# A change to a kernel

A Trainium2 kernel in raw Bass. Each change is traced through the code before it is run; then its result is given, and at the end why.

## The inputs

From the reference program:

~~~python
D_MODEL = 1024
BATCH = 1
SEQ = 256
DEPTH = 2
N_MIXERS = 2
CONV_WIDTH = 3
HEAD_DIM = 64
N_Q_HEADS = D_MODEL // HEAD_DIM
N_KV_HEADS = 4
GROUP = N_Q_HEADS // N_KV_HEADS
WINDOW = 128
BLOCK = 128
D_FF = ((8 * D_MODEL // 3 + 255) // 256) * 256
QKV_WIDTH = (N_Q_HEADS + 2 * N_KV_HEADS) * HEAD_DIM
N_CONV_LAYERS = (DEPTH + 1) // 2
N_ATTN_LAYERS = DEPTH // 2
EPS = 1e-6
A_Q_HEADS = 8
A_KV_HEADS = 2
A_BLOCK = 128
ROPE_THETA = 10000.0
B_HEADS = 8
GRID_W = 64
NA_MAX_KH = 8
NA_KW = 16
NA_QBLOCK_W = 16
NA_SPAN_W = 2 * NA_KW
A_Q_DIM = A_Q_HEADS * HEAD_DIM
A_KV_DIM = A_KV_HEADS * HEAD_DIM
B_DIM = B_HEADS * HEAD_DIM
ATTN_IN = A_Q_DIM + 2 * A_KV_DIM + 3 * B_DIM
ATTN_OUT = A_Q_DIM + B_DIM
SSM_D_INNER = 2 * D_MODEL
SSM_HEAD_DIM = 64
SSM_HEADS = SSM_D_INNER // SSM_HEAD_DIM
SSM_GROUPS = 8
SSM_STATE = 128
SSM_CONV = 5
SSM_CHUNK = 128
SSM_CONV_DIM = SSM_D_INNER + 2 * SSM_GROUPS * SSM_STATE
SSM_IN = SSM_D_INNER + SSM_CONV_DIM + 2 * SSM_HEADS
LN_EPS = 1e-5
def setup_inputs(seed=0):
    out = dict(first_inputs(seed))
    for name, value in second_inputs(seed + 1).items():
        if name != "x":
            out[name + "_2"] = value
    return out
def setup_inputs(seed=0):
    import zlib
    import numpy as np
    out = dict(_drawn_inputs(seed))
    spreads = {}
    factors = {'attn_q_gain': 4.981,
     'attn_k_gain': 4.91,
     'attn_sinks': 24.669,
     'attn_sink_2': 56.764,
     'attn_rpb_2': 6.652,
     'ssm_conv_b_2': 5.511,
     'ssm_D_2': 6.99,
     'ssm_norm_w_2': 3.208}
    for name, (base, spread) in spreads.items():
        noise = np.random.default_rng([zlib.crc32(name.encode()), seed]).standard_normal(out[name].shape)
        drawn = base * np.exp(spread * noise) if base else spread * noise
        out[name] = __import__('jax').numpy.asarray(drawn.astype(out[name].dtype))
    for name, factor in factors.items():
        out[name] = (out[name] * factor).astype(out[name].dtype)
    return out
~~~

## The kernel

This version passes the check below. Parts that the changes do not touch are left out, as marked.

~~~python
import math
from contextlib import ExitStack
import numpy as np
import concourse.bass as bass
from concourse import mybir
F32 = mybir.dt.float32
F32R = mybir.dt.float32r
ALU = mybir.AluOpType
ACT = mybir.ActivationFunctionType
AX = mybir.AxisListType.X
P = 128
T = 256
MT = T // P
D = 1024
KT = D // P
SLOTS = 3
CHUNK = 2048
WIDE = CHUNK // KT
EPS = 1e-6
LN_EPS = 1e-5
HD = 64
# ... lines 22 to 34 left out
CONV, FFN0, SWA, FFN1, NA, MLP0, SSM, MLP1 = 0, 16, 49, 59, 92, 105, 137, 170
# ... lines 36 to 38 left out
    def up(self, *key):
        self.n += 1
        assert self.at.setdefault(key, self.n) == self.n, key
        return self.sem, 1
    def __call__(self, *key):
        return self.sem, self.at[key] if self.known else 1
class Tally:
# ... lines 46 to 52 stand in the diff
def f32(ap):
    return ap.bitcast(F32)
def build(nc, A):
    ctx = ExitStack()
    with ctx:
        def sem(name):
            return ctx.enter_context(nc.semaphore(name))
        signals = []
        def signal(name):
            signals.append(Signal(sem(name)))
            return signals[-1]
        at = [(nc.sbuf_base + 31) // 32 * 32]
        def place(name, shape, dtype=F32, offset=None):
            if offset is None:
# ... lines 67 to 70 left out
        whi = [place(f"whi{s}", [P, CHUNK], F32R)[0] for s in range(SLOTS)]
        wlo = [place(f"wlo{s}", [P, CHUNK], F32R)[0] for s in range(SLOTS)]
        x, _ = place("x", [P, MT, D])
        h, h_at = place("h", [P, MT, D])
# ... lines 75 to 84 left out
        lnrow, lnrow_at = place("lnrow", [P, 2, D])
        zero, zero_at = place("zero", [P, 256], F32R)
        shared = at[0]
        ps = ctx.enter_context(nc.psum_tensor("ps", [P, 8, 512], F32))
# ... lines 89 to 130 left out
        def scratch(n):
            small_at[0] += n
            return small[:, small_at[0] - n:small_at[0]]
# ... lines 134 to 136 left out
        def bank2(b):
            return ps[:, b, :].rearrange("p (a n) -> p a n", a=2)
        def w8(t):
            return t[:, :].rearrange("p (k n) -> p k n", k=KT)
        def w2(t):
            return t[:, :].rearrange("p (k n) -> p k n", k=2)
        def column(name, k):
            return params[:, PAR[name] + k:PAR[name] + k + 1]
        PIECES = {"conv": 4, "ffn0": 2, "swa": 4, "ffn1": 2, "na": 4, "mlp0": 2, "ssm": 4, "mlp1": 2}
        RMS, LN = ("conv", "ffn0", "swa"), ("na", "mlp0", "ssm", "mlp1")
        stats = {}
        for name, pieces in PIECES.items():
            if name in RMS:
# ... lines 150 to 159 stand in the diff
        head_total, head_mean, head_rms = ([scratch(MT * 4) for _ in range(5)] for _ in range(3))
        negated = scratch(24)
        rows_of = {st: [scratch(4 * 6) for _ in range(2)] for st in ("swa", "na")}
        rate = scratch(64)
        totals = scratch(16)
        pair_mean, pair_rms = ([scratch(4) for _ in range(4)] for _ in range(2))
        raw_landed = [sem(f"raw_landed{s}") for s in range(SLOTS)]
        const_landed = [sem(f"const_landed{n}") for n in range(6)]
        X_IN, IDENT_IN, PARAMS_IN, TABLE_IN, ROWS_IN = (0, 1), 2, 3, 4, 5
# ... lines 169 to 171 left out
        multiplied, part, turned = signal("multiplied"), signal("part_multiplied"), signal("acts_turned")
        heads_turned, scored, probs_turned, mixed = (signal(n) for n in ("heads_turned", "scored", "probs_turned", "mixed"))
        dt_turned, xs_turned, bordered = (signal(n) for n in ("dt_turned", "xs_turned", "bordered"))
        gram, cum_summed, crossed, inner, y_turned = (signal(n) for n in ("gram", "cum_summed", "crossed", "inner", "y_turned"))
        parts_turned = signal("parts_turned")
        rounded, squared, act_hi = (signal(n) for n in ("chunk_rounded", "squared", "act_hi"))
        low_copied, mix_hi, silu, hid_hi = (signal(n) for n in ("low_copied", "mix_hi", "silu", "hid_hi"))
        copied, head_squared, qk_hi, exped = (signal(n) for n in ("qkv_copied", "head_squared", "qk_hi", "exped"))
        probs_copied, out_hi, dt_act = (signal(n) for n in ("probs_copied", "out_hi", "dt_act"))
        windowed, conved, z_gated, xs_copied = (signal(n) for n in ("windowed", "conved", "z_gated", "xs_copied"))
        edged, decayed, y_squared, y_hi = (signal(n) for n in ("edged", "decayed", "y_squared", "y_hi"))
        gram_copied, masks_made, cols_made = (signal(n) for n in ("gram_copied", "masks_made", "cols_made"))
        split, added, stat, summed, scaled = (signal(n) for n in ("chunk_split", "added", "stat", "summed", "scaled"))
        joined = signal("joined")
        act_lo, u_made, tap, conv_gated, mix_lo = (signal(n) for n in ("act_lo", "u_made", "tap", "conv_gated", "mix_lo"))
        prod, hid_lo, head_summed, head_normed, qk_lo = (
            signal(n) for n in ("prod", "hid_lo", "head_summed", "head_normed", "qk_lo"))
        biased, weigh_step, topped, normed, out_lo = (signal(n) for n in ("biased", "weigh_step", "topped", "normed", "out_lo"))
        near_biased, rope_step, roped, dt_step = (signal(n) for n in ("near_biased", "rope_step", "roped", "dt_step"))
        ssm_tap, edge_scaled, parts_step, rows_made = (signal(n) for n in ("ssm_tap", "edge_scaled", "parts_step", "rows_made"))
        decays_added, made, carry, summed_y, y_lo = (signal(n) for n in ("decays_added", "made", "carry", "summed_y", "y_lo"))
        averaged, centred = signal("averaged"), signal("centred")
        eps_set = signal("eps_set")
        zeroed, halved, mean_made, rms_made = (signal(n) for n in ("zeroed", "halved", "mean_made", "rms_made"))
        cleared, sinks_negated, bias_made, edges_cleared = (
            signal(n) for n in ("u_cleared", "sinks_negated", "bias_made", "edges_cleared"))
        xdec_made, skip_made, y_gated, y_scaled = (
            signal(n) for n in ("xdec_made", "skip_made", "y_gated", "y_scaled"))
        def down_behind(t, last):
            return last - 2 if t == last else t - 1 if 0 < t < last - 1 else None
        def ffn_up(c0, t, q):
            return c0 + q if t == 0 else c0 + 2 + 3 * (t - 1) + q - (t == D_FF // 256 - 1)
        def ffn_down(c0, t):
# ... lines 205 to 212 left out
        def ssm_out(half, n):
            return SSM + 25 + 4 * half + n
        def swa_group(n):
            m, g = divmod(n, 4)
            return dict(m=m, nk=m + 1, g=g, q=2 * g, k=lambda u: g, v=lambda u: D + 256 + g * HD, out=2 * g,
# ... lines 218 to 245 left out
        def turn_place(half, k):
            if half == 0:
                return (TOP, 1, 2)[k % 3], 0
            return ((2, 0), (2, T), (TOP, 0), (TOP, T), (4, 0), (5, 0), (6, 0), (7, 0))[k]
        def turned_with(half, k):
            return k | 1 if half == 1 and k < 4 else k
# ... lines 252 to 256 left out
            bank = n if n < 2 else ((2, 3), (0, 1))[n - 2][m]
            return ps[:, bank, m * T:(m + 1) * T]
        def turn_bank(m, j):
            return ps[:, ACC + 2 * m + j, :]
        def conv_tile(G, j):
            return (4 * G, 4 * G + 2, 16 + 2 * G, 24 + 2 * G)[j]
        def conv_dest(G, j):
            return (xs_t[:, G % 2, 0:2, :], xs_t[:, G % 2, 2:4, :], bc_t[:, 0:2, :], bc_t[:, 2:4, :])[j]
# ... lines 265 to 273 stand in the diff
                    e.dma_start(dst, src).then_inc(raw_landed[c % SLOTS], 16)
            def columns(c, w, first):
                a_, b_ = w8(raw[c % SLOTS]), w.rearrange("(k p) n -> p k n", p=P)[:, :, first:first + WIDE]
                load(c, [(a_[:, 0:4, :], b_[:, 0:4, :]), (a_[:, 4:8, :], b_[:, 4:8, :])])
            def down(c, w, t):
                a_ = w2(raw[c % SLOTS])
                load(c, [(a_[:, k, :], w[t * 2 * P + k * P:t * 2 * P + (k + 1) * P, :]) for k in range(2)])
# ... lines 281 to 285 left out
            def ffn(c0, layer):
                w, wd = A["ffn_w_gate_up"][layer], A["ffn_w_down"][layer]
                for t in range(D_FF // 256):
# ... lines 289 to 291 left out
                    if d is not None:
# ... lines 293 to 295 left out
            def mlp(c0, layer):
                w, wd = A["mlp_w1_2"][layer], A["mlp_w2_2"][layer]
                for t in range(D_FF2 // 256):
                    columns(mlp_up(c0, t), w, t * WIDE)
                    d = down_behind(t, D_FF2 // 256 - 1)
                    if d is not None:
# ... lines 302 to 304 left out
            for j in range(4):
                for n, off in enumerate((0, 2 * D, D)):
                    columns(CONV + 3 * j + n, A["conv_w_in"][0], j * WIDE + off)
            for n in range(4):
                columns(CONV + 12 + n, A["conv_w_out"][0], n * WIDE)
# ... lines 310 to 333 left out
            for m in range(MT):
                for j in range(2):
                    e.wait_ge(*scaled(8, m, j))
                    e.dma_start(A["out"][0, m * P:(m + 1) * P, 512 * j:512 * j + 512], x[:, m, 512 * j:512 * j + 512]).then_inc(out_landed, 16)
# ... lines 338 to 340 left out
        def pe_program(e):
            free = {}
            def take(b):
                if b in free:
                    e.wait_ge(*free.pop(b))
# ... lines 346 to 348 left out
            def feature_products(s, ks=range(KT), fs=range(2)):
                hi, lo = w8(whi[s]), w8(wlo[s])
                for f in fs:
                    out, cols = ps[:, s, f * T:(f + 1) * T], slice(f * P, (f + 1) * P)
# ... lines 353 to 357 left out
            def wide_high(s, b, ks=range(KT), m=0, opens=True, fs=(0, 1)):
                hi, tile = w8(whi[s]), slice(m * P, (m + 1) * P)
                for f in fs:
                    out = ps[:, b + f, :].rearrange("p (a n) -> p a n", a=2)[:, :, tile]
                    for k in ks:
                        last = e.matmul(out, hi[:, k, f * P:(f + 1) * P], act[:, :, k, tile], start=k == 0 and opens, stop=False,
                                        skip_group_check=True)
                return last
            def wide_low(s, b, fs=(0, 1)):
                lo = w8(wlo[s])
                for f in fs:
                    for k in range(KT):
                        last = e.matmul(ps[:, b + f, 0:T], lo[:, k, f * P:(f + 1) * P], act[:, 0, k, :], start=False,
                                        stop=k == KT - 1, skip_group_check=True)
                return last
            def wide_products(s, b, ks=range(KT)):
                hi, lo = w8(whi[s]), w8(wlo[s])
                for f in range(2):
                    cols = slice(f * P, (f + 1) * P)
                    for k in ks:
                        e.matmul(ps[:, b + f, :].rearrange("p (a n) -> p a n", a=2), hi[:, k, cols], act[:, :, k, :],
                                 start=k == 0, stop=False, skip_group_check=True)
                        last = e.matmul(ps[:, b + f, 0:T], lo[:, k, cols], act[:, 0, k, :], start=False, stop=k == KT - 1,
                                        skip_group_check=True)
                return last
            def token_products(s, xhi, xlo, place_of, m, ks=range(KT), opens=True, passes=(0, 1, 2)):
                hi, lo = w8(whi[s]), w8(wlo[s])
                out = place_of(m)
                for k in ks:
                    xh, xl = (v[:, k, m * P:(m + 1) * P] for v in (xhi, xlo))
                    for n, (x_, w_) in enumerate(((xh, hi), (xh, lo), (xl, hi))):
                        if n in passes:
                            last = e.matmul(out, x_, w_[:, k, :], start=opens and k == n == 0, stop=k == KT - 1 and n == passes[-1],
                                            skip_group_check=True)
                return last
            def bank_of(s):
                return lambda m: ps[:, s, m * T:(m + 1) * T]
            def feature_chunk(c):
                s = c % SLOTS
# ... lines 397 to 415 stand in the diff
                e.wait_ge(*split(c))
                token_products(s, acthi, actlo, bank_of(s), 0)
# ... lines 418 to 431 stand in the diff
                    if n == 4:
                        e.wait_ge(*added("ffn1", m, j))
                    else:
                        e.wait_ge(*scaled(n, m, j))
                    for k in range(4):
                        last = e.transpose(turn_bank(m, j)[:, k * P:(k + 1) * P], src[:, m, (4 * j + k) * P:(4 * j + k + 1) * P], ident)
                    last.then_inc(*turned.up(n, m, j))
            def first_wide_chunks(n, c):
                for i in range(2):
                    take(2 * i)
                    take(2 * i + 1)
                    e.wait_ge(*rounded(c + i))
                    if i == 0:
                        for j in range(2):
                            e.wait_ge(*act_lo(n, 0, j))
# ... lines 447 to 453 left out
                for i in range(2):
                    for j in range(2):
                        if i == 0:
                            e.wait_ge(*act_lo(n, 1, j))
                        wide_high((c + i) % SLOTS, 2 * i, range(4 * j, 4 * j + 4), m=1, opens=False)
                    e.wait_ge(*split(c + i))
                    wide_low((c + i) % SLOTS, 2 * i).then_inc(*multiplied.up(c + i))
                    free[2 * i] = free[2 * i + 1] = joined(c + i)
            def first_token_chunks(n, c):
                s, s2 = c % SLOTS, (c + 1) % SLOTS
                take(s)
                e.wait_ge(*split(c))
                for j in range(2):
                    e.wait_ge(*act_lo(n, 0, j))
# ... lines 468 to 471 left out
                e.wait_ge(*rounded(c + 1))
# ... lines 473 to 476 left out
                for j in range(2):
                    e.wait_ge(*act_lo(n, 1, j))
                    last = token_products(s, acthi, actlo, bank_of(s), 1, range(4 * j, 4 * j + 4), opens=False)
                last.then_inc(*multiplied.up(c))
                e.wait_ge(*split(c + 1))
                token_products(s2, acthi, actlo, bank_of(s2), 0, passes=(1,), opens=False)
                token_products(s2, acthi, actlo, bank_of(s2), 1, opens=False).then_inc(*multiplied.up(c + 1))
            def project(st, c0, n_norm, piece_ready):
                for n in range(D // WIDE):
# ... lines 486 to 493 left out
                    e.wait_ge(*split(c))
                    if n == 0:
# ... lines 496 to 499 left out
                        last.then_inc(*multiplied.up(c))
                    elif n == 1:
                        token_products(s, mixhi, mixlo, place_of, 0)
                        token_products(s, mixhi, mixlo, place_of, 1, opens=False).then_inc(*multiplied.up(c))
                    else:
                        token_products(s, mixhi, mixlo, place_of, 0).then_inc(*part.up(st, 0, n))
                for n in (2, 3):
# ... lines 507 to 512 left out
                    last.then_inc(*multiplied.up(c))
# ... lines 514 to 526 left out
            def last_downs(st, before, hs_before, c, hs, hidden, n_norm):
                for n in range(2):
                    down_tile(before % SLOTS, hs_before, 0, n)
                e.wait_ge(*split(c))
# ... lines 531 to 536 left out
                down_tile(before % SLOTS, hs_before, 1, 1).then_inc(*multiplied.up(before))
# ... lines 538 to 548 left out
                down_tile(c % SLOTS, hs, 1, 1, (1,)).then_inc(*multiplied.up(c))
# ... lines 550 to 561 left out
            def ffn(st, c0, norm):
                last = D_FF // 256 - 1
                for t in range(last + 1):
# ... lines 565 to 570 left out
                    if d is not None:
                        c = ffn_down(c0, d)
                        e.wait_ge(*split(c))
                        e.wait_ge(*hid_lo(st, d, 1))
                        down_products(c % SLOTS, d % 3, d == 0).then_inc(*multiplied.up(c))
                e.wait_ge(*split(c0 + 31))
                e.wait_ge(*hid_lo(st, last - 1, 1))
                last_downs(st, c0 + 31, (last - 1) % 3, c0 + 32, last % 3, hid_lo(st, last, 1), norm + 1)
            def mlp(st, c0, norm):
                last = D_FF2 // 256 - 1
                for t in range(last + 1):
# ... lines 582 to 586 left out
                    if d is not None:
                        c = mlp_down(c0, d)
                        e.wait_ge(*split(c))
                        e.wait_ge(*hid_lo(st, d, 0))
                        down_products(c % SLOTS, d % 3, d == 0).then_inc(*multiplied.up(c))
                e.wait_ge(*split(c0 + 30))
# ... lines 593 to 668 left out
            def na():
# ... lines 670 to 675 left out
                cols = lambda c0: lambda m: qkv[:, m, c0:c0 + P]
# ... lines 677 to 689 left out
            def ssm():
                sz, s = SSM % SLOTS, SSM_DT % SLOTS
                take(sz)
                e.wait_ge(*split(SSM))
                for j in range(2):
                    e.wait_ge(*act_lo(6, 0, j))
                    token_products(sz, acthi, actlo, bank_of(sz), 0, range(4 * j, 4 * j + 4))
                take(s)
                e.wait_ge(*rounded(SSM_DT))
                wide_high(s, s - 1, m=0, fs=(1,))
                turn_tile(6, 1)
                for j in range(2):
                    e.wait_ge(*act_lo(6, 1, j))
                    last = token_products(sz, acthi, actlo, bank_of(sz), 1, range(4 * j, 4 * j + 4), opens=False)
                last.then_inc(*multiplied.up(SSM))
                free[sz] = z_gated(0)
                wide_high(s, s - 1, m=1, opens=False, fs=(1,))
                e.wait_ge(*split(SSM_DT))
                wide_low(s, s - 1, (1,)).then_inc(*multiplied.up(SSM_DT))
                def turn_dt():
                    e.wait_ge(*joined(SSM_DT))
# ... lines 711 to 733 left out
                def turn_parts():
                    e.wait_ge(*parts_step("split"))
# ... lines 736 to 738 left out
                def make_gram(g):
# ... lines 740 to 743 left out
                    else:
                        e.wait_ge(*parts_step("split"))
# ... lines 746 to 780 left out
                def turn_y(half, k):
# ... lines 782 to 784 left out
                    last.then_inc(*y_turned.up(half, k))
# ... lines 786 to 829 left out
                e.wait_ge(*split(ssm_out(0, 0)))
# ... lines 831 to 836 left out
                out_products(0, 0, 1).then_inc(*multiplied.up(ssm_out(0, 0)))
# ... lines 838 to 840 left out
                e.wait_ge(*split(ssm_out(0, 1)))
# ... lines 842 to 846 left out
                out_products(0, 1, 1).then_inc(*multiplied.up(ssm_out(0, 1)))
                outputs(13)
                for n in (2, 3):
# ... lines 850 to 852 left out
                    e.wait_ge(*split(ssm_out(0, n)))
                    out_products(0, n, 0)
                    out_products(0, n, 1).then_inc(*multiplied.up(ssm_out(0, n)))
                    outputs(12 + n)
                for n in range(2):
                    e.wait_ge(*split(ssm_out(1, n)))
# ... lines 859 to 866 left out
                out_products(1, 0, 1, range(4, KT)).then_inc(*multiplied.up(ssm_out(1, 0)))
                for m in range(MT):
                    last = out_products(1, 1, m, range(4, KT))
                last.then_inc(*multiplied.up(ssm_out(1, 1)))
                for n in (2, 3):
                    e.wait_ge(*split(ssm_out(1, n)))
                    last = out_products(1, n, 0)
                last.then_inc(*part.up("ssm", 0, 3))
                out_products(1, 2, 1).then_inc(*multiplied.up(ssm_out(1, 2)))
                out_products(1, 3, 1, range(4))
                turn_tile(7, 0, (0,))
                out_products(1, 3, 1, range(4, 8)).then_inc(*multiplied.up(ssm_out(1, 3)))
                turn_tile(7, 0, (1,))
                for n in range(4):
                    free[n] = added("ssm", 1, 3)
            e.wait_ge(*zeroed())
# ... lines 883 to 891 stand in the diff
            ffn("ffn1", FFN1, 3)
            na()
            mlp("mlp0", MLP0, 5)
            ssm()
            mlp("mlp1", MLP1, 7)
        def act_program(e):
            def hi(c):
# ... lines 899 to 902 left out
                if c >= SLOTS:
                    e.wait_ge(*multiplied(c - SLOTS))
                e.activation(whi[s][:, :], raw[s][:, :], ACT.Copy).then_inc(*rounded.up(c))
            def square(st, m, piece):
                if st not in RMS:
                    return
                n = D // PIECES[st]
                cols, at_ = slice(piece * n, (piece + 1) * n), m * (PIECES[st] + 1) + piece
                e.wait_ge(*added(st, m, piece))
                e.activation(h[:, m, cols], x[:, m, cols], ACT.Square, scale=1.0 / math.sqrt(D),
                             accum_out=stats[st][:, at_:at_ + 1]).then_inc(*squared.up(st, m, piece))
            def make_input_acts():
                e.wait_ge(const_landed[PARAMS_IN], 16)
                for b in range(4):
                    e.wait_ge(*turned(0, b))
                    for k in (2 * b, 2 * b + 1):
                        e.activation(acthi[:, k, :], bank2(ACC + b)[:, k % 2, :], ACT.Copy,
                                     scale=column("norm_mixer0", k)).then_inc(*act_hi.up(0, k))
            def make_acts(n, m):
                for j in range(2):
                    e.wait_ge(*turned(n, m, j))
# ... lines 924 to 933 left out
            def load_rows(n, *vs):
                if n in (2, 6, 8):
                    e.wait_ge(*scaled(n - 1, 1, 1))
                for k, v in enumerate(vs):
                    e.dma_start(lnrow[:, k, :], v.rearrange("(a d) -> a d", a=1).to_broadcast([P, D])).then_inc(rows_landed[n], 16)
            def copy_low(c, i, before):
                e.wait_ge(*multiplied(c))
                if before is not None:
                    e.wait_ge(*joined(before))
# ... lines 943 to 962 left out
            def ffn(st, c0):
                last = D_FF // 256 - 1
                for t in range(last + 1):
                    for q in range(2):
# ... lines 967 to 969 left out
                        e.wait_ge(*joined(c))
# ... lines 971 to 995 left out
            def turn_heads(st, key, b, dest, n, gain=None):
                e.wait_ge(*heads_turned(st, key))
                e.activation(dest[0][:, n:n + 2, :], bank2(b), ACT.Copy,
                             scale=column(gain, 0) if gain else 1.0).then_inc(*qk_hi.up(st, key))
# ... lines 1000 to 1034 left out
            def swa(c0):
                for n in range(6):
                    c = c0 + n
                    hi(c + 2)
                    e.wait_ge(*multiplied(c))
                    e.activation(qkv[:, :, n * WIDE:(n + 1) * WIDE], bank2(c % SLOTS), ACT.Copy).then_inc(*copied.up("swa", n))
                    if n < 5:
# ... lines 1042 to 1044 left out
                        e.activation(h[:, :, 0:4 * HD], qkv[:, :, n * WIDE:(n + 1) * WIDE], ACT.Square).then_inc(*head_squared.up(n))
# ... lines 1046 to 1055 left out
            def na(c0):
                for n in range(9):
                    c = c0 + n
                    hi(c + 2)
                    e.wait_ge(*multiplied(c))
                    e.activation(qkv[:, :, n * WIDE:(n + 1) * WIDE], bank2(c % SLOTS), ACT.Copy).then_inc(*copied.up("na", n))
# ... lines 1062 to 1072 left out
            def ssm():
                def z_gate(n):
                    c = ssm_step(n // 2, 2 + 3 * (n % 2))
                    e.wait_ge(*multiplied(c))
# ... lines 1077 to 1083 left out
                e.wait_ge(*multiplied(SSM_DT))
                e.activation(dt_t, ps[:, SSM_DT % SLOTS, T:2 * T], ACT.Copy).then_inc(*low_copied.up(SSM_DT))
                def window_chunk(i, G, j):
                    q, c, first_tile = i % 2, ssm_step(G, (0, 1, 3, 4)[j]), conv_tile(G, j)
                    e.wait_ge(*multiplied(c))
# ... lines 1089 to 1092 left out
                    e.activation(window[:, q, :, 2:T + 2], bank2(c % SLOTS), ACT.Copy).then_inc(*windowed.up(G, j, 0))
# ... lines 1094 to 1111 left out
                def dt_log():
                    e.wait_ge(*dt_step("minus_abs"))
                    e.activation(e_, e_, ACT.Exp).then_inc(*dt_act.up("exp"))
                    e.wait_ge(const_landed[ROWS_IN], 16)
# ... lines 1116 to 1152 left out
                def square_y(n):
                    (g, m), par = item(n), n % 2
                    e.wait_ge(*y_gated(n))
                    e.activation(carried[:, par, :, :].rearrange("p u n -> p (u n)"), y[:, m, 4 * HD * g:4 * HD * (g + 1)],
                                 ACT.Square, accum_out=totals[:, 2 * g + m:2 * g + m + 1]).then_inc(*y_squared.up(n))
                def turn_y(half, k):
                    b, c = turn_place(half, k)
                    e.wait_ge(*y_turned(half, turned_with(half, k)))
                    e.activation((acthi, mixhi)[half][:, k, :], ps[:, b, c:c + T], ACT.Copy,
                                 scale=column("ssm_norm", KT * half + k)).then_inc(*y_hi.up(half, k))
# ... lines 1163 to 1235 left out
                    square_y(11 + n)
                hi(ssm_out(1, 0) + 2)
                square_y(15)
                e.wait_ge(*cum_summed(15))
                load_rows(7, A["ln1_g_2"][1], A["ln1_b_2"][1])
                for k in range(4, KT):
                    turn_y(1, k)
# ... lines 1243 to 1253 stand in the diff
            e.wait_ge(*act_lo(0, 3))
            e.dma_start(table[:, P:], A["table"][:, P:]).then_inc(const_landed[TABLE_IN], 16)
            e.dma_start(rows[:, :], A["rows"].to_broadcast([P, ROW_N])).then_inc(const_landed[ROWS_IN], 16)
            load_rows(1, A["norm_ffn"][0])
            conv(CONV)
            project("conv", CONV + 12, 1)
            load_rows(2, A["norm_mixer"][1])
# ... lines 1261 to 1264 left out
            load_rows(6, A["ln2_g_2"][0], A["ln2_b_2"][0])
            mlp("mlp0", MLP0)
            ssm()
            load_rows(8, A["ln2_g_2"][1], A["ln2_b_2"][1])
            mlp("mlp1", MLP1)
        def dve_program(e):
            def lo(c):
                if c >= N_CHUNKS:
                    return
                s = c % SLOTS
                e.wait_ge(*rounded(c))
                e.tensor_tensor(wlo[s][:, :], raw[s][:, :], f32(whi[s][:, :]), ALU.subtract).then_inc(*split.up(c))
            def add(st, src, m, piece):
                n = D // PIECES[st]
                v, at_ = x[:, m, piece * n:(piece + 1) * n], m * PIECES[st] + piece
                if st in LN:
                    e.scalar_tensor_tensor(out=v, in0=v, scalar=ALPHA, in1=src, op0=ALU.mult, op1=ALU.add).then_inc(*added.up(st, m, piece))
                    e.wait_ge(*added(st, m, piece))
                    e.bn_stats(stats[st][:, 6 * at_:6 * at_ + 6], v).then_inc(*stat.up(st, m, piece))
# ... lines 1284 to 1293 stand in the diff
                        last = e.scalar_tensor_tensor(
# ... lines 1295 to 1300 stand in the diff
                if n < 4:
                    e.wait_ge(*squared(st, m, PIECES[st] - 1))
                    e.wait_ge(*eps_set(st))
                    width = PIECES[st] + 1
                    e.tensor_reduce(mean_square[n][:, m:m + 1], stats[st][:, m * width:(m + 1) * width], AX,
                                    ALU.add).then_inc(*summed.up(n, m))
                    if m == 0:
                        e.wait_ge(rows_landed[n], 16)
                    e.wait_ge(*rms_made(n, m))
                    for j in range(2):
                        cols = slice(512 * j, 512 * j + 512)
                        e.scalar_tensor_tensor(out=h[:, m, cols], in0=x[:, m, cols], scalar=r, in1=lnrow[:, 0, cols],
                                               op0=ALU.mult, op1=ALU.mult).then_inc(*scaled.up(n, m, j))
                else:
                    width = 6 * PIECES[st]
                    e.wait_ge(*stat(st, m, PIECES[st] - 1))
                    e.bn_aggr(mean_var[n][:, 2 * m:2 * m + 2], stats[st][:, m * width:(m + 1) * width]).then_inc(*averaged.up(n, m))
                    e.wait_ge(*averaged(n, m))
                    e.tensor_scalar(mean[n][:, m:m + 1], mean_var[n][:, 2 * m + 1:2 * m + 2], LN_EPS, None, ALU.add).then_inc(*summed.up(n, m))
                    e.wait_ge(*summed(n, m))
# ... lines 1321 to 1327 left out
                    e.wait_ge(*rms_made(n, m))
                    for j, v in enumerate(halves):
                        e.wait_ge(*centred(n, m, j))
                        e.scalar_tensor_tensor(out=v, in0=v, scalar=r, in1=lnrow[:, 1, 512 * j:512 * j + 512],
                                               op0=ALU.mult, op1=ALU.add).then_inc(*scaled.up(n, m, j))
            def make_acts(n, m):
                for j in range(2):
                    e.wait_ge(*act_hi(n, m, j))
                    e.tensor_tensor(actlo[:, 4 * j:4 * j + 4, m * P:(m + 1) * P], turn_bank(m, j).rearrange("p (k n) -> p k n", k=4),
                                    f32(acthi[:, 4 * j:4 * j + 4, m * P:(m + 1) * P]), ALU.subtract).then_inc(*act_lo.up(n, m, j))
# ... lines 1338 to 1349 left out
            def conv(c0):
                for j in range(4):
# ... lines 1352 to 1358 left out
                    e.wait_ge(*joined(c + 1))
                    e.tensor_tensor(u_sb[:, :, 2:T + 2], sum_sb[:, (j + 1) % 2, :, :], sum_sb[:, j % 2, :, :], ALU.mult).then_inc(*u_made.up(j))
                    for n in range(3):
                        for f in range(2):
# ... lines 1363 to 1368 left out
                            else:
                                e.wait_ge(*tap(j, n - 1, f))
                                e.scalar_tensor_tensor(out=y_sb[:, f, :], in0=src, scalar=w, in1=y_sb[:, f, :],
                                                       op0=ALU.mult, op1=ALU.add).then_inc(*tap.up(j, n, f))
                    lo(c + 4)
                    join(c + 2, 3 * j + 2)
                    e.wait_ge(*joined(c + 2))
# ... lines 1376 to 1379 left out
            def join(c, i):
                b = 2 * (i % 2)
                e.wait_ge(*low_copied(c))
                e.tensor_tensor(sum_sb[:, i % 2, :, :], ps[:, b:b + 2, 0:T], low_sb[:, i % 2, :, :], ALU.add).then_inc(*joined.up(c))
            def project(st, c0, norm):
                for n in range(2):
                    lo(c0 + n + 2)
                    e.wait_ge(*multiplied(c0 + n))
# ... lines 1388 to 1390 left out
                def sum_tile(m):
                    for n in (2, 3):
                        if m == 0:
                            e.wait_ge(*part(st, 0, n))
                        else:
                            e.wait_ge(*multiplied(c0 + n))
                        add(st, project_place(n, m), m, n)
                next_stage(norm, c0 + 5, sum_tile)
            def down_sums(st, c):
                def sum_tile(m):
                    for n in range(2):
                        if m == n == 1:
                            e.wait_ge(*multiplied(c))
# ... lines 1404 to 1426 left out
            def mlp(st, c0):
                last = D_FF2 // 256 - 1
                product = prod_sb[:, 0, :].rearrange("p (a n) -> p a n", a=2)
                for t in range(last + 1):
# ... lines 1431 to 1433 left out
                    e.wait_ge(*joined(c))
# ... lines 1435 to 1449 left out
            def attend(st):
                def weigh(n):
# ... lines 1452 to 1459 left out
                    elif n == 0:
                        e.wait_ge(const_landed[TABLE_IN], 16)
                    if n >= 3:
                        e.wait_ge(*probs_turned(st, n - 3))
                    e.scalar_tensor_tensor(out=p4, in0=s4, scalar=SCALE, in1=g["bias"], op0=ALU.mult, op1=ALU.add).then_inc(*biased.up(st, n))
# ... lines 1465 to 1467 left out
                    e.tensor_reduce(neg, p4, AX, ALU.max).then_inc(*weigh_step.up(st, n))
# ... lines 1469 to 1471 left out
                    else:
# ... lines 1473 to 1479 left out
                        e.tensor_tensor(sunk4, sink, neg4, ALU.add).then_inc(*topped.up(st, n, 1))
                def normalise(n):
# ... lines 1482 to 1486 left out
                    if g["sink"] is not None:
                        e.tensor_tensor(den, den, es, ALU.add).then_inc(*weigh_step.up(st, n, "den"))
# ... lines 1489 to 1507 left out
            def head_norm(n):
                is_key, first = n == 4, 4 * n
                e.wait_ge(*head_squared(n))
                e.tensor_reduce(spread(head_total[n], [4, MT], [1, 4]),
                                spread(h[:, 0, :], [D, MT], [HD, 4], [1, HD]), AX, ALU.add).then_inc(*head_summed.up(n))
                r = head_rms[n]
                e.wait_ge(*rms_made("head", n))
# ... lines 1515 to 1536 left out
            def near_bias(m):
# ... lines 1538 to 1540 left out
                for g in (1, 0):
# ... lines 1542 to 1544 left out
                    e.tensor_tensor(rpb_tile(m, g).rearrange("p u (a n) -> p u a n", a=4), mirrored, near,
                                    ALU.add).then_inc(*near_biased.up(m, g))
            def rope():
                half = HD // 2
# ... lines 1549 to 1582 left out
            def ssm():
# ... lines 1584 to 1592 left out
                def bias_dt():
                    e.wait_ge(*dt_turned())
                    e.wait_ge(const_landed[ROWS_IN], 16)
                    e.tensor_tensor(two(dt_v), spread(ps[:, SSM_DT % SLOTS, T + 64:], [P, 2], [1, 64]),
                                    over_m(rows[:, ROW["dt_bias"]:]), ALU.add).then_inc(*dt_step.up("biased"))
                    e.wait_ge(*dt_step("biased"))
                    e.scalar_tensor_tensor(out=e_, in0=dt_v, scalar=-1.0, in1=dt_v, op0=ALU.mult, op1=ALU.min).then_inc(*dt_step.up("minus_abs"))
                def log_ratio():
                    e.wait_ge(*dt_act("exp"))
                    e.tensor_scalar(u_, e_, 1.0, None, ALU.add).then_inc(*dt_step.up("one_plus"))
# ... lines 1603 to 1606 left out
                    e.scalar_tensor_tensor(out=u_, in0=u_, scalar=-1.0, in1=same, op0=ALU.add, op1=ALU.add).then_inc(*dt_step.up("less"))
                    e.wait_ge(*dt_step("less"))
                    e.reciprocal(u_, u_).then_inc(*dt_step.up("inverse"))
                def make_dt():
# ... lines 1611 to 1613 left out
                    e.tensor_tensor(u_, u_, same, ALU.add).then_inc(*dt_step.up("mended"))
# ... lines 1615 to 1617 left out
                    e.scalar_tensor_tensor(out=dt, in0=dt_v, scalar=0.0, in1=u_, op0=ALU.max, op1=ALU.add).then_inc(*dt_step.up("dt"))
# ... lines 1619 to 1640 left out
                def make_parts():
# ... lines 1642 to 1649 left out
                    e.tensor_copy(part(2), less).then_inc(*parts_step.up("rounded"))
                    e.wait_ge(*parts_step("rounded"))
                    e.tensor_tensor(part(3), less, f32(part(2)), ALU.subtract).then_inc(*parts_step.up("split"))
                def make_rows():
                    e.wait_ge(*parts_turned())
                    parts = ps[:, 7, :].rearrange("p (a n) -> p a n", a=4)
# ... lines 1656 to 1660 left out
                def decays(n):
# ... lines 1662 to 1666 left out
                    e.tensor_tensor(out, decay[:, par, 0, :], decay[:, par, 1, :], ALU.add).then_inc(*decays_added.up(n))
# ... lines 1668 to 1671 left out
                def outputs(n):
                    (g, m), par = item(n), n % 2
                    c = 0 if m == 1 else 64
                    half = lambda k: spread(ps[:, 6 + par, 4 * HD * k:], [HD, 4], [1, HD])
# ... lines 1676 to 1682 left out
                    e.tensor_tensor(carried[:, par, :, :], carried[:, par, :, :], skipped[:, par, :, :], ALU.add).then_inc(*carry.up(n, 1))
                    e.wait_ge(*carry(n, 1))
                    e.tensor_tensor(carried[:, par, :, :], half(0), carried[:, par, :, :], ALU.add).then_inc(*summed_y.up(n))
                def turn_y(half, k):
                    b, c = turn_place(half, k)
                    hi_part, lo_part = ((acthi, actlo), (mixhi, mixlo))[half]
                    e.wait_ge(*y_hi(half, turned_with(half, k)))
                    e.scalar_tensor_tensor(out=lo_part[:, k, :], in0=ps[:, b, c:c + T], scalar=column("ssm_norm", KT * half + k),
                                           in1=f32(hi_part[:, k, :]), op0=ALU.mult, op1=ALU.subtract).then_inc(*y_lo.up(half, k))
# ... lines 1692 to 1755 left out
                for n in range(2):
                    e.wait_ge(*multiplied(ssm_out(1, n)))
# ... lines 1758 to 1760 left out
                def sum_tile(m):
                    if m == 0:
                        e.wait_ge(*part("ssm", 0, 3))
                    else:
                        e.wait_ge(*multiplied(ssm_out(1, 3)))
# ... lines 1766 to 1779 left out
        def pool_program(e):
            def rsqrt(key, total, n, count, eps, mean_, out):
                e.tensor_scalar(mean_, total, 1.0 / n, eps, ALU.mult, ALU.add).then_inc(*mean_made.up(*key))
                e.wait_ge(*mean_made(*key))
                e.tensor_tensor(out, mean_, minus_half[:, 0:count], ALU.pow).then_inc(*rms_made.up(*key))
            def rms_norm(n):
                for m in range(MT):
                    e.wait_ge(*summed(n, m))
                    e.tensor_tensor(rms[n][:, m:m + 1], mean_square[n][:, m:m + 1], minus_half[:, 0:1], ALU.pow).then_inc(*rms_made.up(n, m))
            def layer_norm(n):
                for m in range(MT):
                    e.wait_ge(*summed(n, m))
                    e.tensor_tensor(rms[n][:, m:m + 1], mean[n][:, m:m + 1], minus_half[:, 0:1], ALU.pow).then_inc(*rms_made.up(n, m))
            def ssm():
# ... lines 1794 to 1813 left out
                def norm_pair(G):
                    e.wait_ge(*y_squared(4 * G + 3))
                    rsqrt(("pair", G), totals[:, 4 * G:4 * G + 4], 4 * HD, 4, 1e-5, pair_mean[G], pair_rms[G])
                    e.wait_ge(*rms_made("pair", G))
# ... lines 1818 to 1821 left out
                e.wait_ge(*act_lo(6, 1, 1))
                e.memset(window[:, :, :, :], 0.0).then_inc(*edges_cleared.up())
                for G in range(4):
                    for k in range(6):
                        n = 4 * (G - 1) + ITEM_STEP[k] if G and k in ITEM_STEP else None
                        if n is not None:
# ... lines 1828 to 1830 left out
                        if n is not None:
# ... lines 1832 to 1835 left out
                    if k < 3:
                        prepare(12 + k + 1)
                    if k == 0:
                        norm_pair(2)
                    gate_y(12 + k)
                norm_pair(3)
            e.memset(f32(zero[:, :]), 0.0).then_inc(*zeroed.up())
# ... lines 1843 to 1851 stand in the diff
            e.wait_ge(const_landed[ROWS_IN], 16)
            e.tensor_scalar(negated, rows[:, 0:24], -1.0, None, ALU.mult).then_inc(*sinks_negated.up())
            for n in range(5):
                e.wait_ge(*head_summed(n))
                rsqrt(("head", n), head_total[n], HD, MT * 4, EPS, head_mean[n], head_rms[n])
            e.wait_ge(const_landed[TABLE_IN], 16)
            for n in range(N_GROUPS):
# ... lines 1859 to 1867 left out
            rms_norm(3)
            e.wait_ge(*scaled(3, 1, 1))
            rpb = A["rpb"]
            (sh, _), (sr, _), _ = rpb.ap
            for n in (1, 2, 3, 0):
                m, g = divmod(n, 2)
                if n == 0:
                    e.wait_ge(*multiplied(FFN1 + 32))
# ... lines 1876 to 1918 left out
def shape_tables():
# ... lines 1920 to 1938 left out
    half = HD // 2
# ... lines 1940 to 1954 left out
def kernel(**inputs):
# ... lines 1956 to 1971 left out
    A = {name: nc.dram_tensor(f"in_{name}", a.shape, mybir.dt.from_np(a.dtype), kind="ExternalInput").ap()
         for name, a in arrays.items()}
    A["out"] = nc.dram_tensor("out", get["x"].shape, F32, kind="ExternalOutput").ap()
# ... lines 1975 to 1977 left out
~~~

## The check

Each version is built for the chip and then run in the instruction-level simulator with its race detector on. The run must end, and the outputs must be finite and agree with the reference within bounds. A version can fail by a data race, a semaphore race, a deadlock, NaN or inf, wrong values, a read of memory that it has not written, or a refusal by the build. The simulator fills memory that was never written with NaN and refuses most reads of bytes that still belong to an earlier tile.

## Change 1, to the kernel above

~~~diff
--- before.py
+++ after.py
@@ -46,7 +46,7 @@
     def step(self, *args, **kwargs):
         return self
     matmul = transpose = activation = dma_start = memset = step
-    tensor_tensor = tensor_scalar = scalar_tensor_tensor = tensor_reduce = tensor_copy = step
+    tensor_tensor = tensor_tensor_reduce = tensor_scalar = scalar_tensor_tensor = tensor_reduce = tensor_copy = step
     reciprocal = bn_stats = bn_aggr = wait_ge = then_inc = step
 def spread(ap, *dims):
     return bass.AP(ap.tensor, ap.offset, [list(ap.ap[0]), *[list(d) for d in dims]])
@@ -150,10 +150,10 @@
                 stats[name] = scratch(MT * (pieces + 1))
             elif name in LN:
                 stats[name] = scratch(MT * pieces * 6)
-        stats["in"] = totals_in = scratch(MT)
+        stats["in"] = scratch(5)
+        IN_PARTS = (slice(0, 2), slice(2, 5))
         NORM_OF = ["in", "conv", "ffn0", "swa", "ffn1", "na", "mlp0", "ssm", "mlp1"]
-        mean_in = scratch(MT)
-        mean_square = {n: scratch(MT) for n in (1, 2, 3)}
+        mean_square = {n: scratch(MT) for n in (0, 1, 2, 3)}
         mean_var = {n: scratch(2 * MT) for n in range(5, 9)}
         mean = {n: scratch(MT) for n in (5, 6, 7, 8)}
         rms = {n: scratch(MT) for n in (0, 1, 2, 3, 5, 6, 7, 8)}
@@ -265,9 +265,10 @@
         def item(n):
             return n // MT, n % MT
         def sp_program(e):
-            for m in range(MT):
-                e.dma_start(x[:, m, :], A["x"][0, m * P:(m + 1) * P, :]).then_inc(const_landed[X_IN[m]], 16)
+            e.dma_start(x[:, 0, :], A["x"][0, 0:P, :]).then_inc(const_landed[X_IN[0]], 16)
             def load(c, halves):
+                if c == 1:
+                    e.wait_ge(const_landed[X_IN[1]], 16)
                 if c >= SLOTS:
                     e.wait_ge(*split(c - SLOTS))
                 for dst, src in halves:
@@ -397,19 +398,25 @@
                 take(s)
                 e.wait_ge(*split(c))
                 feature_products(s).then_inc(*multiplied.up(c))
-            def wide_chunk(c, i, norm=None):
+            def wide_chunk(c, i):
                 s, b = c % SLOTS, 2 * (i % 2)
                 take(b)
                 take(b + 1)
                 e.wait_ge(*split(c))
-                if norm is None:
-                    last = wide_products(s, b)
-                else:
-                    for p in range(4):
-                        e.wait_ge(*act_lo(norm, p))
-                        last = wide_products(s, b, (2 * p, 2 * p + 1))
-                last.then_inc(*multiplied.up(c))
+                wide_products(s, b).then_inc(*multiplied.up(c))
                 free[b] = free[b + 1] = joined(c)
+            def first_chunk():
+                hi = w8(whi[CONV])
+                e.wait_ge(*rounded(CONV))
+                for p in range(4):
+                    e.wait_ge(*act_lo(0, p))
+                    for f in range(2):
+                        for k in (2 * p, 2 * p + 1):
+                            e.matmul(bank2(f), hi[:, k, f * P:(f + 1) * P], act[:, :, k, :], start=k == 0, stop=False,
+                                     skip_group_check=True)
+                e.wait_ge(*split(CONV))
+                wide_low(CONV, 0).then_inc(*multiplied.up(CONV))
+                free[0] = free[1] = joined(CONV)
             def token_chunk(c):
                 s = c % SLOTS
                 take(s)
@@ -418,14 +425,15 @@
                 token_products(s, acthi, actlo, bank_of(s), 1, opens=False).then_inc(*multiplied.up(c))
             def turn_input():
                 keep_warm(24)
-                for b in range(4):
-                    for k in (2 * b, 2 * b + 1):
-                        for m in range(MT):
-                            if b == 0 and k == 0:
-                                e.wait_ge(*scaled(0, m))
+                for m in range(MT):
+                    for b in range(4):
+                        if b % 2 == 0:
+                            e.wait_ge(*scaled(0, m, b // 2))
+                        for k in (2 * b, 2 * b + 1):
                             last = e.transpose(ps[:, ACC + b, (k % 2) * T + m * P:(k % 2) * T + (m + 1) * P],
                                                h[:, m, k * P:(k + 1) * P], ident)
-                    last.then_inc(*turned.up(0, b))
+                        if m:
+                            last.then_inc(*turned.up(0, b))
             def turn_tile(n, m, js=(0, 1)):
                 src = h if n in (1, 2, 3) else x
                 for j in js:
@@ -883,9 +891,9 @@
             keep_warm(24)
             e.wait_ge(const_landed[IDENT_IN], 16)
             turn_input()
-            for j in range(4):
-                for n in range(3):
-                    wide_chunk(CONV + 3 * j + n, 3 * j + n, 0 if j == n == 0 else None)
+            first_chunk()
+            for n in range(1, 12):
+                wide_chunk(CONV + n, n)
             project("conv", CONV + 12, 1, lambda p: mix_lo(p))
             ffn("ffn0", FFN0, 1)
             swa()
@@ -1243,11 +1251,14 @@
                 for n in (1, 2):
                     hi(ssm_out(1, n) + 2)
                 next_stage(7, "ssm", MLP1 + 1, ())
+            e.dma_start(x[:, 1, :], A["x"][0, P:T, :]).then_inc(const_landed[X_IN[1]], 16)
             e.dma_start(table[:, 0:P], A["table"][:, 0:P]).then_inc(const_landed[IDENT_IN], 16)
             e.dma_start(params[:, :], A["params"]).then_inc(const_landed[PARAMS_IN], 16)
             for m in range(MT):
+                n = (D, D // 2)[m]
                 e.wait_ge(const_landed[X_IN[m]], 16)
-                e.activation(h[:, m, :], x[:, m, :], ACT.Square, accum_out=stats["in"][:, m:m + 1]).then_inc(*squared.up("in", m, 0))
+                e.activation(h[:, m, 0:n], x[:, m, 0:n], ACT.Square, scale=1.0 / math.sqrt(D),
+                             accum_out=stats["in"][:, 2 * m:2 * m + 1]).then_inc(*squared.up("in", m, 0))
             hi(0)
             make_input_acts()
             hi(1)
@@ -1284,10 +1295,25 @@
                 else:
                     e.tensor_tensor(v, src, v, ALU.add).then_inc(*added.up(st, m, piece))
             def input_norm():
-                e.wait_ge(*rms_made(0))
+                def mean(m):
+                    e.wait_ge(*squared("in", m, 0))
+                    if m:
+                        e.wait_ge(*squared("in", 1, 1))
+                    else:
+                        e.wait_ge(*eps_set("in"))
+                    e.tensor_reduce(mean_square[0][:, m:m + 1], stats["in"][:, IN_PARTS[m]], AX, ALU.add).then_inc(*summed.up(0, m))
+                mean(0)
+                e.wait_ge(const_landed[X_IN[1]], 16)
+                half = x[:, 1, 512:D]
+                e.tensor_tensor_reduce(out=h[:, 1, 512:D], in0=half, in1=half, scale=1.0 / D, scalar=0.0, op0=ALU.mult, op1=ALU.add,
+                                       accum_out=stats["in"][:, 3:4]).then_inc(*squared.up("in", 1, 1))
                 for m in range(MT):
-                    e.tensor_scalar(h[:, m, :], x[:, m, :], rms[0][:, m:m + 1], None, ALU.mult).then_inc(*scaled.up(0, m))
-                lo(0)
+                    if m:
+                        mean(1)
+                    e.wait_ge(*rms_made(0, m))
+                    for j in range(2):
+                        cols = slice(512 * j, 512 * j + 512)
+                        e.tensor_scalar(h[:, m, cols], x[:, m, cols], rms[0][:, m:m + 1], None, ALU.mult).then_inc(*scaled.up(0, m, j))
                 for b in range(4):
                     e.wait_ge(*act_hi(0, 2 * b + 1))
                     for k in (2 * b, 2 * b + 1):
@@ -1295,6 +1321,7 @@
                             out=actlo[:, k, :], in0=bank2(ACC + b)[:, k % 2, :], scalar=column("norm_mixer0", k),
                             in1=f32(acthi[:, k, :]), op0=ALU.mult, op1=ALU.subtract)
                     last.then_inc(*act_lo.up(0, b))
+                lo(0)
             def scale(n, m):
                 st = NORM_OF[n]
                 r = rms[n][:, m:m + 1]
@@ -1843,9 +1870,11 @@
             e.memset(minus_half, -0.5).then_inc(*halved.up())
             for st in RMS:
                 e.memset(spread(stats[st][:, PIECES[st]:], [PIECES[st] + 1, MT], [1, 1]), EPS).then_inc(*eps_set.up(st))
+            for parts in IN_PARTS:
+                last = e.memset(stats["in"][:, parts.stop - 1:parts.stop], EPS)
+            last.then_inc(*eps_set.up("in"))
             e.wait_ge(*halved())
-            e.wait_ge(*squared("in", 1, 0))
-            rsqrt((0,), totals_in, D, MT, EPS, mean_in, rms[0])
+            rms_norm(0)
             e.memset(u_sb[:, :, :], 0.0).then_inc(*cleared.up())
             rms_norm(1)
             rms_norm(2)
~~~

### Trace

1. Hunks in order.
 - `Tally` gains `tensor_tensor_reduce` as a recording stub.
 - `stats["in"]` becomes 5 columns, with `IN_PARTS` 0:2 and 2:5. `mean_square` gains key 0, and `totals_in` and `mean_in` go.
 - SP loads x row tile 0 only. `load(1)` waits on `const_landed[1]`.
 - PE: `wide_chunk` loses `norm`. `first_chunk` uses banks 0 and 1. `turn_input` loops m outside b.
 - PE main: one `first_chunk()`, then `wide_chunk(CONV + n, n)` for n = 1..11.
 - ACT: DMA of x tile 1; squares of 1024 columns for m=0 and 512 for m=1.
 - DVE: `input_norm` is rewritten, with a `tensor_tensor_reduce` that increments `squared`. `lo(0)` moves to the end.
 - Pool: EPS memsets for "in", and `rms_norm(0)` in place of `rsqrt`.

2. Columns of `stats["in"]`. For m=0, ACT writes column 0 (`2 * m`), Pool writes column 1 (`parts.stop - 1`), and DVE reduces 0:2. For m=1, ACT writes column 2, DVE writes column 3, Pool writes column 4, and DVE reduces 2:5. All five columns have a writer. Only the second memset increments `eps_set`. Each Q7 core serves its instructions in order and completion needs all eight, so the first memset has landed too.

3. Scale. ACT squares with `scale=1.0 / math.sqrt(D)`, giving x²/D. DVE uses `scale=1.0 / D` on x·x. Sum plus EPS is the mean square plus EPS, and `rms_norm(0)` raises it to -0.5. The arithmetic matches the removed `rsqrt`.

4. x landing. Tile 1 is sent from ACT with 16 on `const_landed[1]`. ACT waits for it in its m loop, DVE waits before reading `half`, and SP waits in `load(1)`. The issue of this DMA comes first in ACT's stream, so SP cannot block it.

5. h. ACT writes h[:,1,0:512] and DVE writes h[:,1,512:1024], which are disjoint. The scaling writes for m=0 follow `rms_made(0, 0)`, which depends on the ACT square of tile 0. Those for m=1 follow `mean(1)`, which waits on both squares. Operands of the new instruction are all in SBUF with one start partition, so the two-input quadrant hazard does not arise.

6. PE. `turn_input` increments `turned(0, b)` only at m=1, after the m=0 transposes. Matmuls and transposes complete in program order, so one increment covers both. `scaled(0, m, b // 2)` at b=0 and b=2 covers k=0..3 and k=4..7, matching 512-column halves. In `first_chunk`, k=0 opens each of banks 0 and 1 over the full 512 columns. Later products accumulate, and `wide_low` ends with `start=False`. Nothing is in `free` at that point, so the absent `take` drops no wait.

7. `lo(0)` at the end: PE needs `split(CONV)` only after `act_lo(0, 3)`. ACT's `hi(0)` precedes `make_input_acts()`, so `rounded(0)` is there. SP's `load(3)` waits on `split(0)`, a later but reachable point. No cycle appears there.

8. Numbering of `squared`. `up` does `self.n += 1` and stores that number in `self.at[key]`, and a wait uses `self.at[key]` as the threshold. So one Signal carries a single count, in the order in which the programs are traced. Until now every printed `squared.up` sat in `act_program`. Now `e.tensor_tensor_reduce(...).then_inc(*squared.up("in", 1, 1))` sits in `dve_program`. What number does it get?

9. The lines that run the programs are left out. They are defined in the order sp, pe, act, dve, pool, and the signals are declared in groups PE, ACT, DVE, Pool. With ACT traced before DVE, the counts are:
 - ("in",0,0) = 1 and ("in",1,0) = 2.
 - `square` follows for the RMS stages. conv has 2·4 = 8, ffn0 has 2·2 = 4 and swa has 2·4 = 8, if each piece is squared once, giving 3..22.
 - DVE's ("in",1,1) becomes 23.

10. Run it. DVE `mean(0)` waits `squared >= 1`, satisfied by ACT. The `tensor_tensor_reduce` adds one, and with ACT's two squares the semaphore stands at 3. Then m=0 is scaled, and `mean(1)` waits `squared >= 2` and next `e.wait_ge(*squared("in", 1, 1))`, which is `squared >= 23`. ACT's next square is `e.wait_ge(*added("conv", m, piece))`. `added` comes from DVE after `input_norm`, and DVE is standing inside it. The value stays at 3.

11. The rest then stops. Pool waits on `summed(0, 1)`, PE waits on `scaled(0, 1, 0)`, and ACT waits on `turned(0, 0)` in `make_input_acts`. Nothing left can increment `squared`.

12. Under ACT-first numbering there is a second defect. The wait `squared >= 2` can be met by one ACT square plus DVE's own increment, before ACT's tile 1 square is complete. That is a semaphore race at ("in",1,0), placed just before the blocked wait. Does it matter first? A detector that flags increments from two engines on one semaphore could report it, while the hang holds on every schedule.

13. If DVE were traced before ACT, ("in",1,1) would be 1, ("in",0,0) 2 and ("in",1,0) 3. `mean(0)` would wait for two ACT squares and `mean(1)` for all three increments, and the run would go on. Only that unseen order would rescue the version, and the definition order points the other way.

14. Weighing. Data, shapes, banks and landing waits close. The fault is a DVE increment placed on an ACT-counted signal. The blocked wait in `mean(1)` is certain on every schedule with ACT traced first; the mixed-increment race on the same semaphore ranks second. The forecast is a hang early in the run, with DVE waiting on `squared` for a value only reachable after later layers.

Verdict before the run: it deadlocks (chance of passing: 10 in 100).

### Result

The version failed with a semaphore race.

~~~text
SemaphoreRace: DVE (I-2652) waits for semaphore $135 squared >= 2, which can be met by DVE (I-13967) (incremented it to 2) and also by Activation (I-745) (incremented it to 3): on hardware the wait may pass after either.
~~~

## Trying a fix

Step 12 found it: DVE's I-2652 is the first wait in `mean(1)`, `squared >= 2`. DVE's own I-13967 raised the count to 2, and Activation's I-745 took it to 3. The `tensor_tensor_reduce` needs a DVE-counted signal; `stat` already is one, without another semaphore.

~~~diff
--- before.py
+++ after.py
@@ -1299,5 +1299,5 @@
                     e.wait_ge(*squared("in", m, 0))
                     if m:
-                        e.wait_ge(*squared("in", 1, 1))
+                        e.wait_ge(*stat("in", 1, 1))
                     else:
                         e.wait_ge(*eps_set("in"))
@@ -1307,5 +1307,5 @@
                 half = x[:, 1, 512:D]
                 e.tensor_tensor_reduce(out=h[:, 1, 512:D], in0=half, in1=half, scale=1.0 / D, scalar=0.0, op0=ALU.mult, op1=ALU.add,
-                                       accum_out=stats["in"][:, 3:4]).then_inc(*squared.up("in", 1, 1))
+                                       accum_out=stats["in"][:, 3:4]).then_inc(*stat.up("in", 1, 1))
                 for m in range(MT):
                     if m:
~~~

With the patch every printed increment of `squared` comes from ACT, so a count of 2 means both input squares of ACT. `stat("in", 1, 1)` becomes 1 in DVE's order, ahead of the `bn_stats` increments, whose numbers shift by one together with their waits. The key is new. The remaining risk is a second fault behind the first: the unsignalled first EPS memset, the reordered transposes, or a left-out use of `stat` on another engine. The printed waits speak against these. Chance of passing: 84 in 100.

The patched version passed the check.

The run confirms that the race is gone and that no second fault shows in the simulator; it was not made on a chip. The patch cures the fault: `squared` is raised by ACT alone, and both waits in `mean(1)` remain, each on one engine's count. No overlap and no part of the change is given up. The printed code shows no other place with this slip.

## Why change 1 failed

The message shows the deciding rule: an increment that a wait for at least a count did not count races with it when it can meet the wait in place of a counted one and is ordered after neither the wait nor the increments that were counted. Here the wait for 2 could count ACT's first square and DVE's own increment, and ACT's second square is ordered after neither DVE's increment nor the wait. Before the change, every printed increment of `squared` was ACT's, so its value followed one engine's order.

A chip would be harmed too. By the Trainium skill's overview the engines are unsynchronized, so the reported wait may pass before ACT's tile 1 square is complete. By itself that would let `mean(1)` reduce column 2 before ACT writes it. In the failing version the next wait, on `squared("in", 1, 1)`, stands in between. With ACT traced first, as the message shows, that number also counts ACT's squares of the later stages, so it is above 3. The wait would never be met, and the chip would hang there (not run).

The trace in hindsight. Step 12 found the reported race exactly, then ranked it second: "the hang holds on every schedule". Step 14 repeated that ranking. The order in which the faults are met was not followed through: step 12 itself said that the ambiguous wait was "placed just before the blocked wait". A checker that reports at the ambiguous wait stops before any hang shows.

Step 12 also made the report depend on what a detector "could report", although the stated check lists a semaphore race as a failure of its own.

Step 13 holds for the order it supposes. With DVE traced first, `mean(0)` waits for 2 before DVE has incremented `squared`, so only ACT's two squares can meet that wait. DVE's increment is then always the third, and the wait for 3 in `mean(1)` needs all of them. The message shows that this was not the order used.

The patched version removes both faults. The race goes because DVE no longer raises `squared`, so a count of 2 needs both of ACT's input squares. The hang goes because the number that DVE waits for its own square no longer counts ACT's later squares.

To carry over. When a change makes a second engine increment a counting semaphore that one engine had raised alone, check each wait on it for an increment that the count can leave out and that is ordered after neither the wait nor the increments counted, and take the waits in program order before ranking a hang above the race.
